# A change to a kernel

A Trainium2 kernel in Tile for eight cores. Each change is traced through the code before it is run; then its result is given, and at the end why.

## The inputs

From the reference program:

~~~python
D_MODEL = 2048
BATCH = 1
SEQ = 256
DEPTH = 2
CHUNK = 64
N_META = 16
N_A_LAYERS = DEPTH // 2
N_B_LAYERS = DEPTH - N_A_LAYERS
SSD_EXPAND = 2
SSD_D_INNER = SSD_EXPAND * D_MODEL
SSD_HEADDIM = 64
SSD_HEADS = SSD_D_INNER // SSD_HEADDIM
SSD_GROUPS = 8
SSD_HEADS_PER_GROUP = SSD_HEADS // SSD_GROUPS
SSD_STATE = 128
SSD_CONV = 4
SSD_CONV_DIM = SSD_D_INNER + 2 * SSD_GROUPS * SSD_STATE
SSD_IN_DIM = SSD_D_INNER + SSD_CONV_DIM + SSD_HEADS
SB_HEAD_DIM = 128
SB_HEADS = D_MODEL // SB_HEAD_DIM
SB_WIDTH = SB_HEADS * SB_HEAD_DIM
Q_BLOCK = 128
FFN_HIDDEN = -(-8 * D_MODEL // (3 * 256)) * 256
EPS = 1e-6
kernel_name = "yoco_ssd_stickbreaking_hybrid"
_drawn_inputs = setup_float32
def setup_float32(seed: int = 0) -> dict:
    key = jax.random.key(0)
    ks = jax.random.split(key, 24)
    f32 = jnp.float32
    def nrm(k, shape, scale):
        return jax.random.normal(k, shape, f32) * scale
    x = nrm(ks[0], (BATCH, SEQ, D_MODEL), 1.0)
    meta_tokens = nrm(ks[1], (N_META, D_MODEL), 1.0)
    norm_mix = 1.0 + nrm(ks[2], (DEPTH, D_MODEL), 0.02)
    norm_ffn = 1.0 + nrm(ks[3], (DEPTH, D_MODEL), 0.02)
    ssd_in_proj = nrm(ks[4], (N_A_LAYERS, D_MODEL, SSD_IN_DIM), D_MODEL ** -0.5)
    ssd_conv_w = nrm(ks[5], (N_A_LAYERS, SSD_CONV, SSD_CONV_DIM), SSD_CONV ** -0.5)
    ssd_conv_b = nrm(ks[6], (N_A_LAYERS, SSD_CONV_DIM), 0.02)
    dt0 = jnp.exp(jax.random.uniform(ks[7], (N_A_LAYERS, SSD_HEADS), f32,
                                     math.log(1e-3), math.log(1e-1)))
    ssd_dt_bias = dt0 + jnp.log(-jnp.expm1(-dt0))
    ssd_a_log = jnp.log(jax.random.uniform(ks[8], (N_A_LAYERS, SSD_HEADS), f32, 1.0, 16.0))
    ssd_d = 1.0 + nrm(ks[9], (N_A_LAYERS, SSD_HEADS), 0.02)
    ssd_norm = 1.0 + nrm(ks[10], (N_A_LAYERS, SSD_D_INNER), 0.02)
    ssd_out_proj = nrm(ks[11], (N_A_LAYERS, SSD_D_INNER, D_MODEL), SSD_D_INNER ** -0.5)
    kv_norm = 1.0 + nrm(ks[12], (D_MODEL,), 0.02)
    w_kv = nrm(ks[13], (D_MODEL, 2 * SB_WIDTH), D_MODEL ** -0.5)
    sb_w_q = nrm(ks[14], (N_B_LAYERS, D_MODEL, SB_WIDTH), D_MODEL ** -0.5)
    sb_w_o = nrm(ks[15], (N_B_LAYERS, SB_WIDTH, D_MODEL), SB_WIDTH ** -0.5)
    ffn_gate_up = nrm(ks[16], (DEPTH, D_MODEL, 2 * FFN_HIDDEN), D_MODEL ** -0.5)
    ffn_down = nrm(ks[17], (DEPTH, FFN_HIDDEN, D_MODEL), FFN_HIDDEN ** -0.5)
    final_norm = 1.0 + nrm(ks[18], (D_MODEL,), 0.02)
    return {"x": x, "meta_tokens": meta_tokens, "norm_mix": norm_mix, "norm_ffn": norm_ffn,
            "ssd_in_proj": ssd_in_proj, "ssd_conv_w": ssd_conv_w, "ssd_conv_b": ssd_conv_b,
            "ssd_dt_bias": ssd_dt_bias, "ssd_a_log": ssd_a_log, "ssd_d": ssd_d,
            "ssd_norm": ssd_norm, "ssd_out_proj": ssd_out_proj, "kv_norm": kv_norm,
            "w_kv": w_kv, "sb_w_q": sb_w_q, "sb_w_o": sb_w_o, "ffn_gate_up": ffn_gate_up,
            "ffn_down": ffn_down, "final_norm": final_norm}
def setup_float32(seed=0):
    import zlib
    import numpy as np
    out = dict(_drawn_inputs(seed))
    spreads = {}
    factors = {'norm_ffn': 3.654,
     'ssd_d': 4.469,
     'ssd_norm': 3.376,
     'kv_norm': 19.421,
     'final_norm': 8.083}
    for name, (base, spread) in spreads.items():
        noise = np.random.default_rng([zlib.crc32(name.encode()), seed]).standard_normal(out[name].shape)
        drawn = base * np.exp(spread * noise) if base else spread * noise
        out[name] = __import__('jax').numpy.asarray(drawn.astype(out[name].dtype))
    for name, factor in factors.items():
        out[name] = (out[name] * factor).astype(out[name].dtype)
    return out
def setup_inputs():
    return {k: jnp.asarray(v).astype(jnp.bfloat16) for k, v in setup_float32(0).items()}
~~~

## The kernel

This version passes the check below. Parts that the changes do not touch are left out, as marked.

~~~python
from contextlib import ExitStack
import ml_dtypes
import numpy as np
import concourse.bass as bass
from concourse import mybir
BF = mybir.dt.bfloat16
FH = mybir.dt.float16
F32 = mybir.dt.float32
AF = mybir.ActivationFunctionType
ALU = mybir.AluOpType
AX = ("core_a", "core_b", "hbm")
GROUPS = [list(range(8))]
EPS = 1e-6
L = 272
HALVES = ((0, 144), (144, 128))
CHUNKS = ((0, 16), (16, 128), (144, 128))
def input_shard_spec():
    return {
# ... lines 19 to 25 left out
        "sb_w_q": (None, None, AX),
        "sb_w_o": (None, None, AX),
# ... lines 28 to 35 left out
        (r > c),
        -(r >= c).astype(np.float32),
        (r < c),
        np.where(r >= c, -1e30, 0.0),
        np.full((128, 128), 1.0 / 2048.0),
        np.full((128, 128), -1.0),
        np.full((128, 128), 1.0),
    ]
    return np.concatenate([np.asarray(m, np.float32) for m in mats], axis=1).astype(
        ml_dtypes.bfloat16
    )
# ... lines 47 to 53 stand in the diff
    wp = es.enter_context(tc.sbuf_pool(name="wp", bufs=1))
    cp = es.enter_context(tc.sbuf_pool(name="cp", bufs=1))
    ap_ = es.enter_context(tc.sbuf_pool(name="act", bufs=1))
    pm = es.enter_context(tc.psum_pool(name="pm", bufs=4))
    pq = es.enter_context(tc.psum_pool(name="pq", bufs=4))
    early = ExitStack()
    tp = early.enter_context(tc.sbuf_pool(name="early", bufs=1))
    def acc():
        return pm.tile([128, 512], F32, name="ps_mm", tag="mm")
    def sm():
# ... lines 64 to 69 stand in the diff
    def dep(later, earlier):
        tc.add_manual_dep(
            later.ins, earlier.ins.name,
            mybir.DependencyInfo(mybir.DependencyClass.Sync, mybir.DependencyReason.DATA),
            reason="weight pacing",
        )
    hist = []
    def wload(dst, src, pace=3):
        d = SP.dma_start(out=dst, in_=src)
        if pace and len(hist) >= pace:
            dep(d, hist[-pace])
        hist.append(d)
    def send(items, stream=0):
        with tc.collective(
            replica_groups=GROUPS, shared_outs=[d for d, _, _ in items], sems=len(items)
        ) as cc:
            incs = []
            for k, (d, s_, dims) in enumerate(items):
                f, r = dims.split(" ", 1)
                pat = f"R {dims} -> S {f} R {r}" if f != "1" else f"R p {r} -> S (R p) {r}"
# ... lines 90 to 102 stand in the diff
    idh = cp.tile([128, 128], FH, name="idh")
    V.tensor_copy(idh[:], cst[:, 0, :])
    IDN, TRI, U, NL, SU, NEG, MEAN, NONE, ONES = (cst[:, i, :] for i in range(9))
    stk = cp.tile([80, 128], BF, name="stk")
    def rows(ap):
        return ap.rearrange("(a p) -> a p", p=128)
    cw, cb = ins["ssd_conv_w"], ins["ssd_conv_b"]
    S.dma_start(out=stk[0:16, :], in_=rows(ins["norm_mix"][0, :]))
    for k in range(4):
        P.dma_start(out=stk[24 + 4 * k : 28 + 4 * k, :], in_=rows(cw[0, k, bass.ds(gpid * 512, 512)]))
    P.dma_start(out=stk[40:44, :], in_=cw[0, :, bass.ds(gpid * 128 + 4096, 128)])
    P.dma_start(out=stk[44:48, :], in_=cw[0, :, bass.ds(gpid * 128 + 5120, 128)])
    S.dma_start(out=stk[16:20, :], in_=ins["norm_ffn"][:, :].rearrange("l (a p) -> (l a) p", p=128))
    S.dma_start(out=stk[20:24, :], in_=rows(ins["ssd_norm"][0, :]))
    S.dma_start(out=stk[48:64, :], in_=rows(ins["kv_norm"][:]))
    S.dma_start(out=stk[64:80, :], in_=rows(ins["norm_mix"][1, :]))
    dtb = cp.tile([128, 8], BF, name="dtb")
    alog = cp.tile([128, 8], BF, name="alog")
    dsk = cp.tile([128, 4], BF, name="dsk")
    S.dma_start(out=dtb[:], in_=ins["ssd_dt_bias"][0:1, :].to_broadcast([128, 8]))
    S.dma_start(out=alog[:], in_=ins["ssd_a_log"][0:1, :].to_broadcast([128, 8]))
    cbr = cp.tile([1, 6, 128], BF, name="cbr")
    P.dma_start(
        out=cbr[:, 0:4, :], in_=cb[0:1, bass.ds(gpid * 512, 512)].rearrange("o (a p) -> o a p", p=128)
    )
    P.dma_start(out=cbr[:, 4, :], in_=cb[0:1, bass.ds(gpid * 128 + 4096, 128)])
    P.dma_start(out=cbr[:, 5, :], in_=cb[0:1, bass.ds(gpid * 128 + 5120, 128)])
    dv = ins["ssd_d"][0:1, :].rearrange("o (i h) -> o h i", h=2)
    with nc.allow_non_contiguous_dma(reason="8 head scalars"):
        P.dma_start(out=dsk[0:64, :], in_=dv[:, 0, :].to_broadcast([64, 4]))
        P.dma_start(out=dsk[64:128, :], in_=dv[:, 1, :].to_broadcast([64, 4]))
    xo = tp.tile([128, 2, 256], BF, name="xo", tag="xe")
    xom = tp.tile([16, 256], BF, name="xom")
    P.dma_start(
        out=xo[:], in_=ins["x"][0, :, bass.ds(gpid * 256, 256)].rearrange("(t p) c -> p t c", p=128)
    )
    P.dma_start(out=xom[:], in_=ins["meta_tokens"][:, bass.ds(gpid * 256, 256)])
    gfin = cp.tile([128, 256], BF, name="gfin")
    P.dma_start(out=gfin[:], in_=ins["final_norm"][:].unsqueeze(0).to_broadcast([128, 256]))
    ip = ins["ssd_in_proj"][0].rearrange("(k p) c -> p k c", p=128)
    w_bc = wp.tile([128, 16, 264], BF, name="w_bc", tag="wbc")
    w_x = wp.tile([128, 16, 512], BF, name="w_x", tag="wx")
    w_z = wp.tile([128, 16, 512], BF, name="w_z", tag="wz")
    SP.dma_start(out=w_bc[:, :, 256:264], in_=ip[:, :, bass.ds(pid * 8 + 10240, 8)])
    for q in range(4):
        ks = slice(4 * q, 4 * q + 4)
        wload(w_x[:, ks, :], ip[:, ks, bass.ds(pid * 512 + 4096, 512)], 0)
    for q in range(2):
        ks = slice(8 * q, 8 * q + 8)
        wload(w_bc[:, ks, 0:128], ip[:, ks, bass.ds(pid * 128 + 8192, 128)], 0)
    for q in range(2):
        ks = slice(8 * q, 8 * q + 8)
        wload(w_bc[:, ks, 128:256], ip[:, ks, bass.ds(pid * 128 + 9216, 128)], 0)
    for q in range(4):
        ks = slice(4 * q, 4 * q + 4)
        wload(w_z[:, ks, :], ip[:, ks, bass.ds(pid * 512, 512)], 0)
    w_out = wp.tile([128, 8, 4, 256], BF, name="w_out")
    wo_ = ins["ssd_out_proj"][0].rearrange("(r i p) c -> p r i c", i=4, p=128)
# ... lines 161 to 178 stand in the diff
        for i in range(5):
            wload(w[:, :, i, :], src[i * 128 : i * 128 + 128])
        wload(w[0:64, :, 5, :], src[640:704])
        return w
    idf = cp.tile([128, 128], F32, name="idf")
    V.tensor_copy(idf[:], IDN)
    onef = cp.tile([8, 128], F32, name="onef")
    V.memset(onef[:], 1.0 / 2048.0)
    onr = cp.tile([1, 144], FH, name="onr")
    V.memset(onr[:], 1.0)
    gv = cp.tile([128, 80], F32, name="gv")
    gssd = cp.tile([128, 4], F32, name="gssd")
    dgd = tp.tile([128, 4, 128], BF, name="dgd")
    dskf = cp.tile([128, 4], F32, name="dskf")
    aneg = cp.tile([128, 8], F32, name="aneg")
    pre = tp.tile([128, 6, L + 3], FH, name="pre")
# ... lines 195 to 225 stand in the diff
            for a in range(2):
                kt = 2 * k2 + a
                cs = slice(kt * 128, kt * 128 + 128)
                o = a * n
                if h == 0:
                    T.transpose(pt[:, o : o + 16], xnm[:, cs], idh[0:16, 0:16])
                    T.transpose(pt[:, o + 16 : o + 144], xn[:, 0, cs], idh[:])
                else:
                    T.transpose(pt[:, o : o + 128], xn[:, 1, cs], idh[:])
            for a in range(2):
                kt = 2 * k2 + a
                o = a * n
                if a:
# ... lines 239 to 245 stand in the diff
    dab = cp.tile([128, 3, 8], F32, name="dab")
    S.activation(aneg[:], alog[:], AF.Exp)
    V.tensor_scalar(aneg[:], aneg[:], -1.0, None, op0=ALU.mult)
    pd = sm()
    for j, (h, t0) in enumerate(((0, 0), (0, 16), (1, 0))):
        for kt in range(16):
            T.matmul(
                pd[:, 8 * j : 8 * j + 8], uT[h][:, kt, t0 : t0 + 128], w_bc[:, kt, 256:264],
                start=(kt == 0), stop=(kt == 15),
            )
    def b3(ap):
        return ap.unsqueeze(1).to_broadcast([128, 3, 8])
    V.tensor_tensor(dtv[:], pd[:, 0:24].rearrange("p (j h) -> p j h", h=8), b3(dtb[:]), op=ALU.add)
    S.activation(dab[:], dtv[:], AF.Abs)
    S.activation(dab[:], dab[:], AF.Exp, scale=-1.0)
    S.activation(dab[:], dab[:], AF.Ln, bias=1.0)
    V.scalar_tensor_tensor(dtv[:], dtv[:], 0.0, dab[:], op0=ALU.max, op1=ALU.add)
    V.tensor_scalar(dt8[:], dtv[:], 0.125, None, op0=ALU.mult)
    V.tensor_tensor(dA[:], dtv[:], b3(aneg[:]), op=ALU.mult)
    dgc = tp.tile([128, 4, 6, 128], BF, name="dgc", tag="dgc")
    for i in (0, 1, 2, 3, 4, 5):
# ... lines 267 to 282 stand in the diff
            vv[j][0:n], bc_heads(dA[0:n, j, :], n, n),
            TRI[0:n, 0:n].unsqueeze(1).to_broadcast([n, 8, n]), op=ALU.mult,
        )
    def decays(j):
        t0, n = CHUNKS[j]
        daxf = dax[j][:].rearrange("p h d -> p (h d)")
        if j > 0:
            pe = sm()
            for i in range(4):
                T.matmul(
                    pe[:, i * n : i * n + n], daxf[0:n, i * 128 : i * 128 + 128], TRI[0:n, 0:n],
                    start=True, stop=True,
                )
            e1[j] = tp.tile([128, 4, n], FH, name=f"e1{j}")
            S.activation(e1[j][:], pe[:, 0 : 4 * n].rearrange("p (i q) -> p i q", q=n), AF.Exp)
        if j < 2:
            p2 = sm()
            T.matmul(p2[0:n, 0:8], U[0:n, 0:n], dA[0:n, j, :], start=True, stop=True)
            e2[j] = tp.tile([128, 8], F32, name=f"e2{j}")
            S.activation(e2[j][0:n, :], p2[0:n, 0:8], AF.Exp)
        dec[j] = tp.tile([128, 8, n], FH, name=f"dec{j}")
        for hh in range(2):
            pseg = sm()
            hs = slice(4 * hh, 4 * hh + 4)
            pv = pseg[0:n, 0 : 4 * n].rearrange("p (h q) -> p h q", q=n)
            T.matmul(pv, U[0:n, 0:n], vv[j][0:n, hs, :], start=True, stop=True)
            S.activation(dec[j][0:n, hs, :], pv, AF.Exp)
        if j == 1:
            nonlocal el
            pl = sm()
            T.matmul(pl[:, 0:512], ONES[0:n, :], daxf[0:n, :], start=True, stop=True)
            el = tp.tile([128, 512], FH, name="el")
            S.activation(el[:], pl[:, 0:512], AF.Exp)
    act = [tp.tile([128, 6, n], FH, name=f"act{h}") for h, (t0, n) in enumerate(HALVES)]
    zg = [tp.tile([128, 4, n], FH, name=f"zg{h}") for h, (t0, n) in enumerate(HALVES)]
    def in_tile(i, h):
        t0, n = HALVES[h]
        ps = acc()
        for kt in range(16):
            w = (
                w_x[:, kt, i * 128 : i * 128 + 128]
                if i < 4
                else w_bc[:, kt, (i - 4) * 128 : (i - 4) * 128 + 128]
            )
            T.matmul(ps[:, 0:n], w, uT[h][:, kt, :], start=(kt == 0), stop=(kt == 15))
        if i % 2:
            S.copy(pre[:, i, 3 + t0 : 3 + t0 + n], ps[:, 0:n])
        else:
            V.tensor_copy(pre[:, i, 3 + t0 : 3 + t0 + n], ps[:, 0:n])
    def silu2(dst, src, n):
        th = tp.tile([128, 144], F32, name="th", bufs=2)
        S.activation(th[:, 0:n], src, AF.Tanh, scale=0.5)
        V.scalar_tensor_tensor(dst, th[:, 0:n], 1.0, src, op0=ALU.add, op1=ALU.mult)
    def conv(i, h):
        t0, n = HALVES[h]
        pc = sm()
        T.matmul(pc[:, 0:n], cbr[:, i, :], onr[:, 0:n], start=True, stop=False)
        for k in range(4):
            T.matmul(
                pc[:, 0:n], dgc[:, k, i, :], pre[:, i, t0 + k : t0 + k + n], start=False, stop=(k == 3)
            )
        silu2(act[h][:, i, :], pc[:, 0:n], n)
    def z_tile(i, h):
        t0, n = HALVES[h]
        ps = acc()
        for kt in range(16):
            T.matmul(
                ps[:, 0:n], w_z[:, kt, i * 128 : i * 128 + 128], uT[h][:, kt, :],
                start=(kt == 0), stop=(kt == 15),
            )
        silu2(zg[h][:, i, :], ps[:, 0:n], n)
    mine_g = [ap_.tile([128, 4, n], FH, name=f"mg{h}") for h, (t0, n) in enumerate(HALVES)]
    recv_g = [ap_.tile([128, 8, 4, n], FH, name=f"rg{h}", tag=f"rg{h}") for h, (t0, n) in enumerate(HALVES)]
    xd, bt, Sst, gt = {}, {}, {}, {}
    for h in range(2):
        gt[h] = tp.tile([128, 4, HALVES[h][1]], F32, name=f"gt{h}")
    def ssd_in(j):
        t0, n = CHUNKS[j]
        h = 0 if j < 2 else 1
        sl = slice(t0 - HALVES[h][0], t0 - HALVES[h][0] + n)
        px = pq.tile([128, 1024], FH, name="px", tag="sm")
        for i in range(4):
            T.transpose(px[0:n, i * 128 : i * 128 + 128], act[h][:, i, sl], idh[:])
        if j < 2:
# ... lines 367 to 375 stand in the diff
        )
        V.tensor_tensor(
            dec[j][0:n], dec[j][0:n],
            cbm[0:n, 0:n].unsqueeze(1).to_broadcast([n, 8, n]), op=ALU.mult,
        )
        if j < 2:
            bt[j] = tp.tile([128, 128], FH, name=f"bt{j}")
            S.copy(bt[j][0:n, :], px[0:n, 512:640])
    def ssd_y(j):
        t0, n = CHUNKS[j]
        h = 0 if j < 2 else 1
        sl = slice(t0 - HALVES[h][0], t0 - HALVES[h][0] + n)
        py = acc()
        for i in range(4):
            T.matmul(
                py[:, i * n : i * n + n], dgd[:, i, :], act[h][:, i, sl],
                start=(i == 0), stop=False, skip_group_check=True,
            )
        if j > 0:
            pof = sm()
            for i in range(4):
                T.matmul(
                    pof[:, i * n : i * n + n], Sst[j - 1][:, i * 128 : i * 128 + 128], act[h][:, 5, sl],
                    start=True, stop=True,
                )
        for hd in range(8):
            po = (hd % 2) * 64
            T.matmul(
                py[po : po + 64, (hd // 2) * n : (hd // 2) * n + n], xd[j][0:n, hd, :], dec[j][0:n, hd, :],
                start=False, stop=True, skip_group_check=True,
            )
# ... lines 407 to 415 stand in the diff
        t0, n = CHUNKS[j]
        xe = tp.tile([128, 8, 64], FH, name="xe", tag="xe", bufs=1)
        P.tensor_tensor(xe[0:n], xd[j][0:n], bc_heads(e2[j][0:n, :], n, 64), op=ALU.mult)
        ps = sm()
        T.matmul(ps[:, 0:512], bt[j][0:n, :], xe[0:n].rearrange("p h d -> p (h d)"), start=True, stop=True)
        Sst[j] = tp.tile([128, 512], FH, name=f"Sst{j}")
        if j == 0:
            V.tensor_copy(Sst[j][:], ps[:, 0:512])
        else:
            P.tensor_tensor(el[:], el[:], Sst[0][:], op=ALU.mult)
# ... lines 426 to 452 stand in the diff
    in_tile(2, 0)
# ... lines 454 to 459 stand in the diff
    for i in (1, 2, 3, 4):
        conv(i, 0)
    in_tile(0, 1)
    conv(5, 0)
    in_tile(1, 1)
    ssd_in(0)
    ssd_in(1)
# ... lines 467 to 499 stand in the diff
            if g is None:
                V.tensor_copy(mh[:, a, :], hout[:, a, :])
            else:
                V.tensor_scalar(mh[:, a, :], hout[:, a, :], gv[:, g + a : g + a + 1], None, op0=ALU.mult)
# ... lines 504 to 536 stand in the diff
            self.wm = wp.tile([128, 16, 2, 64], BF, name=f"w_mix{layer}", tag="wbc")
            self.r3 = [ap_.tile([128, 8, 3, n], FH, name=f"r3{layer}{h}", tag=f"rg{h}") for h, n in enumerate(ns)]
            self.r2 = [ap_.tile([128, 8, 2, n], FH, name=f"r2{layer}{h}", tag=f"r2{h}") for h, n in enumerate(ns)]
            self.r1 = [ap_.tile([64, 8, n], FH, name=f"r1{layer}{h}", tag=f"r1{h}") for h, n in enumerate(ns)]
            self.m3 = [lt.tile([128, 3, n], FH, name="m3", tag=f"m3{h}", bufs=1) for h, n in enumerate(ns)]
            self.m2 = [lt.tile([128, 2, n], FH, name="m2", tag=f"m2{h}", bufs=1) for h, n in enumerate(ns)]
# ... lines 543 to 549 stand in the diff
                self.R = row_scale(self.rs[hf], n)
            R = self.R
            ps = acc()
            if i == 5:
                for kt in range(16):
                    T.matmul(
                        ps[:, 0:n], self.wm[:, kt].rearrange("p s c -> p (s c)"),
                        self.rh[hf][:, kt // 2, kt % 2, :], start=(kt == 0), stop=(kt == 15),
                    )
# ... lines 559 to 565 stand in the diff
                            ps[:, s_ * n : s_ * n + n], w[:, kt, s_, c : c + 128],
                            self.rh[hf][:, kt // 2, kt % 2, :], start=(kt == 0), stop=(kt == 15),
                        )
                g_, u_, m, R1, R2 = ps[:, 0:n], ps[:, n : 2 * n], 128, R[:], R[:]
                dst = self.m3[hf][:, i, :] if i < 3 else self.m2[hf][:, i - 3, :]
            gr = lt.tile([128, 144], F32, name="gr")
            ur = lt.tile([128, 144], F32, name="ur")
            th = lt.tile([128, 144], F32, name="thf")
            V.tensor_tensor(gr[0:m, 0:n], g_, R1, op=ALU.mult)
            S.activation(th[0:m, 0:n], gr[0:m, 0:n], AF.Tanh, scale=0.5)
            V.tensor_tensor(ur[0:m, 0:n], u_, R2, op=ALU.mult)
            V.scalar_tensor_tensor(gr[0:m, 0:n], th[0:m, 0:n], 1.0, gr[0:m, 0:n], op0=ALU.add, op1=ALU.mult)
            V.tensor_tensor(dst, gr[0:m, 0:n], ur[0:m, 0:n], op=ALU.mult)
# ... lines 579 to 591 left out
    h1 = cp.tile([128, 2, L], F32, name="h1", tag="ho")
    rh1, rs1 = stream_tiles("h1", (144, 128), 1)
    def out_proj(hf):
        t0, n = HALVES[hf]
        p2 = []
        for a in range(2):
            ps = acc()
            for r in range(8):
                for i in range(4):
                    T.matmul(
                        ps[:, 0:n], w_out[:, r, i, a * 128 : a * 128 + 128], recv_g[hf][:, r, i, :],
                        start=(r == 0 and i == 0), stop=(r == 7 and i == 3),
                    )
            p2.append(ps[:, 0:n])
# ... lines 606 to 619 stand in the diff
    h2 = cp.tile([128, 2, L], F32, name="h2", tag="he")
    rh2, rs2 = stream_tiles("h2", (144, 128), 2)
    def down0(hf):
        t0, n = HALVES[hf]
        ps = acc()
        ks = list(f0.kpairs(hf))
        for kk, (r, i, m, src) in enumerate(ks):
            for a in range(2):
                T.matmul(
                    ps[:, a * n : a * n + n], w_dn0[0:m, r, i, a * 128 : a * 128 + 128], src,
                    start=(kk == 0 and a == 0), stop=(kk == len(ks) - 1), skip_group_check=True,
                )
        sl = slice(t0, t0 + n)
# ... lines 633 to 658 stand in the diff
            hs = slice(hd * 128, hd * 128 + 128)
            ps = acc()
            for kt in range(16):
                T.matmul(
                    ps[:, 0:n], w_kv[:, kt, 0, hs].bitcast(FH), rh2[hf][:, kt // 2, kt % 2, :],
                    start=(kt == 0), stop=(kt == 15),
                )
            V.tensor_tensor(kT[:, hd, sl], ps[:, 0:n], R[:], op=ALU.mult)
        for hd in range(2):
            hs = slice(hd * 128, hd * 128 + 128)
            ps = acc()
            for kt in range(16):
                T.matmul(
                    ps[:, 0:128], w_qo[:, 0, kt, hs].bitcast(FH),
                    rh2[hf][:, kt // 2, kt % 2, q0 : q0 + 128], start=(kt == 0), stop=(kt == 15),
                )
            V.scalar_tensor_tensor(
                qT[:, hd, hf * 128 : hf * 128 + 128], ps[:, 0:128], 128.0**-0.5, R[:, q0 : q0 + 128],
                op0=ALU.mult, op1=ALU.mult,
            )
        for hd in range(2):
            hs = slice(hd * 128, hd * 128 + 128)
            ps = acc()
            for kt in range(16):
                T.matmul(
                    ps[:, 0:n], w_kv[:, kt, 1, hs].bitcast(FH), rh2[hf][:, kt // 2, kt % 2, :],
                    start=(kt == 0), stop=(kt == 15),
                )
            V.tensor_tensor(vT[:, hd, sl], ps[:, 0:n], R[:], op=ALU.mult)
    def v_tok(hf):
        for j in ((0, 1), (2,))[hf]:
            t0, n = CHUNKS[j]
            pv = pq.tile([128, 1024], FH, name="pv", tag="sm")
            for hd in range(2):
                T.transpose(pv[0:n, hd * 128 : hd * 128 + 128], vT[:, hd, t0 : t0 + n], idh[:])
            V.tensor_copy(vt[0:n, j, :], pv[0:n, 0:256])
    mine_o = [ap_.tile([128, 2, 128], FH, name=f"mo{h}") for h in range(2)]
    recv_o = [ap_.tile([128, 8, 2, 128], FH, name=f"ro{h}", tag=f"rg{h}") for h in range(2)]
    sp, att = {}, {}
    def att_z(hf):
        qs = slice(hf * 128, hf * 128 + 128)
        ab = {}
        pz = {}
        tiles = list(range(hf + 2))
        for j in tiles:
            t0, n = CHUNKS[j]
            pz[j] = sm()
            for hd in range(2):
                T.matmul(
                    pz[j][0:n, hd * 128 : hd * 128 + 128], kT[:, hd, t0 : t0 + n], qT[:, hd, qs],
# ... lines 709 to 714 left out
            s_ = lt.tile([128, 2, 128], FH, name="spt", tag=f"sp{j}{hf}", bufs=1)
# ... lines 716 to 724 left out
    def att_e(hf):
        qs = slice(hf * 128, hf * 128 + 128)
        tiles = list(range(hf + 2))
        for j in reversed(tiles):
            t0, n = CHUNKS[j]
            pE = sm()
            for hd in range(2):
                o_ = pE[0:n, hd * 128 : hd * 128 + 128]
                last = j == tiles[-1]
                T.matmul(o_, kT[:, hd, t0 : t0 + n], qT[:, hd, qs], start=True, stop=False)
                for j2 in tiles[j + 1 :]:
                    m = CHUNKS[j2][1]
                    T.matmul(o_, NONE[0:m, 0:n], sp[hf, j2][0:m, hd, :], start=False, stop=False)
                T.matmul(o_, NL[0:n, 0:n], sp[hf, j][0:n, hd, :], start=False, stop=not last)
                if last:
                    T.matmul(o_, IDN[0:n, 0:n], NEG[0:n, 0:128], start=False, stop=True)
            a_ = lt.tile([128, 2, 128], FH, name="att", tag=f"att{j}", bufs=1)
            S.activation(a_[0:n].rearrange("p h q -> p (h q)"), pE[0:n, 0:256], AF.Exp)
            att[j] = a_
    def att_o(hf):
        tiles = list(range(hf + 2))
        po = acc()
        for hd in range(2):
            for j in reversed(tiles):
                n = CHUNKS[j][1]
# ... lines 750 to 755 left out
    h3 = cp.tile([128, 2, 256], F32, name="h3", tag="ho")
    rh3, rs3 = stream_tiles("h3", (128, 128), 1)
    def w_o(hf):
        p2 = []
        for a in range(2):
            ps = acc()
            for kt in range(16):
                T.matmul(
                    ps[:, 0:128], w_qo[:, 1, kt, a * 128 : a * 128 + 128], recv_o[hf][:, kt // 2, kt % 2, :],
                    start=(kt == 0), stop=(kt == 15),
                )
            p2.append(ps[:, 0:128])
# ... lines 768 to 772 left out
    att_z(0)
    v_tok(0)
    down0(1)
    w_dn1 = load_dn(1)
    att_e(0)
    att_o(0)
    kvq(1)
    att_z(1)
    v_tok(1)
    w_o(0)
# ... lines 783 to 795 stand in the diff
    h3t = cp.tile([128, 2, 256], F32, name="h3t", tag="he")
    for t in range(2):
        pt = sm()
        for a in range(2):
            T.transpose(pt[:, a * 128 : a * 128 + 128], h3[:, a, t * 128 : t * 128 + 128], idf[:])
        S.copy(h3t[:, t, :], pt[:, 0:256])
    recv_f = [ap_.tile([128, 8, 129], F32, name=f"rf{h}", tag=f"h0{h}") for h in range(2)]
    def down1(hf):
        ps = acc()
        ks = list(f1.kpairs(hf))
        for kk, (r, i, m, src) in enumerate(ks):
            T.matmul(ps[:, 0:256], src, w_dn1[0:m, r, i, :], start=(kk == 0), stop=(kk == len(ks) - 1))
        h4 = lt.tile([128, 256], F32, name="h4", bufs=1)
        V.scalar_tensor_tensor(h4[:], ps[:, 0:256], 0.5, h3t[:, hf, :], op0=ALU.mult, op1=ALU.add)
        mf = ap_.tile([128, 129], F32, name=f"mf{hf}")
        jk = lt.tile([128, 256], BF, name="jk", bufs=1)
        S.activation(jk[:], h4[:], AF.Square, accum_out=mf[:, 128:129])
        V.tensor_tensor(mf[:, 0:128].bitcast(BF), h4[:], gfin[:], op=ALU.mult)
        send([(recv_f[hf][:], mf[:], "p c")])
    def final(hf):
        st = lt.tile([128, 1], F32, name="st")
        V.tensor_reduce(
            st[:], recv_f[hf][:, :, 128:129].rearrange("p r o -> p (r o)"),
            axis=mybir.AxisListType.X, op=ALU.add,
        )
        rsqrt(st[:], st[:], 1.0 / 2048.0)
        fo = ap_.tile([128, 8, 256], BF, name="fo", tag=f"rg{hf}")
        V.tensor_scalar(fo[:], recv_f[hf][:, :, 0:128].bitcast(BF), st[:], None, op0=ALU.mult)
        SP.dma_start(out=out[0, hf * 128 : hf * 128 + 128, :], in_=fo[:].rearrange("p r c -> p (r c)"))
    f1.unit(1, 0)
    f1.unit(1, 1)
    f1.unit(1, 2)
    f1.send3(1)
    down1(0)
    f1.unit(1, 3)
    f1.unit(1, 5)
    f1.unit(1, 4)
    f1.send2(1)
# ... lines 834 to 836 left out
~~~

## The check

Each version is built for the chip and then run in the instruction-level simulator with its race detector on. The run must end, and the outputs must be finite and agree with the reference within bounds. A version can fail by a data race, a semaphore race, a deadlock, NaN or inf, wrong values, a read of memory that it has not written, or a refusal by the build. The simulator fills memory that was never written with NaN and refuses most reads of bytes that still belong to an earlier tile. Tile gives a tile its slot at its first write; tiles of one tag take their slots in the order in which the code first writes them, while other ready work may be reordered; a deadlock over slots is found when the kernel is built. The race detector takes semaphore waits and drains, with what follows from them, as order. Queue order serves between TensorE's matmuls and transposes, except in the row-tile case below; on another engine it does not order a compute instruction's write after an earlier compute instruction's read, whatever the distance. It also counts as data races, when nothing orders them, two engines on one PSUM bank and 32-partition quadrant, reads included; two matmuls from different row tiles of one tiling mode into one bank and quadrant; and two Pool instructions in which different Q7 cores both read or both write the same 16 partitions, the cores being counted from each operand's start partition. A wait on an engine's compute instruction covers its earlier compute instructions. Most reads of SBUF or PSUM bytes last written under another tensor's name are refused, padding included.

## Change 1, to the kernel above

~~~diff
--- before.py
+++ after.py
@@ -47,7 +47,7 @@
 def kernel(tc, ins, outs):
     nc = tc.nc
     with ExitStack() as es:
-        es.enter_context(tc.manual_schedule(engines={mybir.EngineType.PE, mybir.EngineType.SP}))
+        es.enter_context(tc.manual_schedule(engines={getattr(mybir.EngineType, e) for e in ("PE", "SP", "Activation", "DVE", "Pool")}))
         _body(tc, nc, ins, outs[0], es)
 def _body(tc, nc, ins, out, es):
     V, S, P, T, SP = nc.vector, nc.scalar, nc.gpsimd, nc.tensor, nc.sync
@@ -64,6 +64,10 @@
         return pq.tile([128, 512], F32, name="ps_sm", tag="sm")
     epst = cp.tile([128, 1], F32, name="epst")
     V.memset(epst[:], EPS)
+    def ln_set():
+        S.preload_act_table_set("natural_log_exp_and_others")
+    def tanh_set():
+        S.preload_act_table_set("exp_and_others")
     def rsqrt(dst, src, scale=1.0):
         S.activation(dst, src, AF.Ln, bias=epst[0 : dst.shape[0], :], scale=scale)
         S.activation(dst, dst, AF.Exp, scale=-0.5)
@@ -90,13 +94,19 @@
                 incs.append(cc.remote_dma_broadcast_einops(d, s_, remote_sem=cc.sems[k], repeat=pat))
             for k, (d, _, _) in enumerate(items):
                 cc.wait_inc(cc.sems[k], incs[k], acquire=[d])
-    pid = SP.partition_id()
-    gpid = P.partition_id()
-    xin = wp.tile([128, 3, 2048], BF, name="xin", tag="wgu2")
+    xin = wp.tile([128, 3, 2048], BF, name="xin", tag="wgu1")
     xm, xt = xin[0:16, 2, :], xin[:, 0:2, :]
     SP.dma_start(out=xt[:, 0, :], in_=ins["x"][0, 0:128, :])
     SP.dma_start(out=xm, in_=ins["meta_tokens"][:, :])
     SP.dma_start(out=xt[:, 1, :], in_=ins["x"][0, 128:256, :])
+    pid = SP.partition_id()
+    gpid = P.partition_id()
+    warm = tp.tile([128, 512], BF, name="warm", tag="sq")
+    V.memset(warm[:], 0.0)
+    pw = sm()
+    for _ in range(14):
+        T.matmul(pw[:], warm[:, 0:128], warm[:], start=True, stop=True)
+    ln_set()
     ctab = nc.inline_tensor(const_table(), name="consts")
     cst = cp.tile([128, 9, 128], BF, name="cst")
     S.dma_start(out=cst[:], in_=ctab[:, :].rearrange("p (a f) -> p a f", f=128))
@@ -161,18 +171,17 @@
     for q in range(4):
         rs = slice(2 * q, 2 * q + 2)
         wload(w_out[:, rs], wo_[:, rs], 3)
-    GC = ((0, 256), (256, 256), (512, 192))
-    def load_gu(layer):
+    GC = ((0, 256), (256, 448))
+    def load_gu(layer, gi):
         src = ins["ffn_gate_up"][layer].rearrange("(k p) c -> p k c", p=128)
-        ws = []
-        for gi, (c0, cn) in enumerate(GC):
-            w = wp.tile([128, 16, 2, cn], BF, name=f"w_gu{layer}{gi}", tag=f"wgu{gi}")
-            for q in range(2):
-                ks = slice(8 * q, 8 * q + 8)
-                wload(w[:, ks, 0, :], src[:, ks, bass.ds(pid * 704 + c0, cn)])
-                wload(w[:, ks, 1, :], src[:, ks, bass.ds(pid * 704 + 5632 + c0, cn)])
-            ws.append(w)
-        return ws
+        c0, cn = GC[gi]
+        w = wp.tile([128, 16, 2, cn], BF, name=f"w_gu{layer}{gi}", tag=f"wgu{gi}")
+        nq = 2 + 2 * gi
+        for q in range(nq):
+            ks = slice(16 // nq * q, 16 // nq * (q + 1))
+            wload(w[:, ks, 0, :], src[:, ks, bass.ds(pid * 704 + c0, cn)])
+            wload(w[:, ks, 1, :], src[:, ks, bass.ds(pid * 704 + 5632 + c0, cn)])
+        return w
     def load_dn(layer):
         w = tp.tile([128, 8, 6, 256], BF, name=f"w_dn{layer}", tag="wdn", bufs=1)
         src = ins["ffn_down"][layer].rearrange("(r f) c -> f r c", f=704)
@@ -195,31 +204,33 @@
     V.memset(pre[:, :, 0:3], 0.0)
     ss0 = cp.tile([128, 3, 2], F32, name="ss0")
     V.memset(ss0[:], 1.0)
-    junk = tp.tile([128, 2, 1024], BF, name="junk", tag="dgc")
+    junk = tp.tile([128, 2048], BF, name="junk", tag="dgc")
     def square_v(dst, src, jk):
         V.scalar_tensor_tensor(jk, src, 1.0, src, op0=ALU.mult, op1=ALU.mult, accum_out=dst)
     def square_s(dst, src, jk):
         S.activation(jk, src, AF.Square, accum_out=dst)
-    for j in (1, 2):
-        square_s(ss0[:, j, 0:1], xt[:, j - 1, 0:1024], junk[:, 0, :])
-        square_v(ss0[:, j, 1:2], xt[:, j - 1, 1024:2048], junk[:, 1, :])
-        if j == 1:
-            square_s(ss0[0:16, 0, 0:1], xm[:, 0:1024], junk[0:16, 0, :])
-            square_v(ss0[0:16, 0, 1:2], xm[:, 1024:2048], junk[0:16, 1, :])
+    SQ = 1408
     r0 = cp.tile([128, 3], F32, name="r0")
+    xn, xnm = xt.bitcast(FH), xm.bitcast(FH)
+    def sq_row(dst, src, n):
+        square_s(dst[:, 0:1], src[:, 0:SQ], junk[0:n, 0:SQ])
+        square_v(dst[:, 1:2], src[:, SQ:], junk[0:n, SQ:])
+    sq_row(ss0[:, 1, :], xt[:, 0, :], 128)
+    sq_row(ss0[0:16, 0, :], xm, 16)
     V.tensor_tensor(r0[:, 0:2], ss0[:, 0:2, 0], ss0[:, 0:2, 1], op=ALU.add)
     rsqrt(r0[:, 0:2], r0[:, 0:2], 1.0 / 2048.0)
+    V.tensor_scalar(xn[:, 0, :], xt[:, 0, :], r0[:, 1:2], None, op0=ALU.mult)
+    V.tensor_scalar(xnm, xm, r0[0:16, 0:1], None, op0=ALU.mult)
+    sq_row(ss0[:, 2, :], xt[:, 1, :], 128)
     V.tensor_tensor(r0[:, 2:3], ss0[:, 2:3, 0], ss0[:, 2:3, 1], op=ALU.add)
     rsqrt(r0[:, 2:3], r0[:, 2:3], 1.0 / 2048.0)
-    xn, xnm = xt.bitcast(FH), xm.bitcast(FH)
-    V.tensor_scalar(xn[:, 0, :], xt[:, 0, :], r0[:, 1:2], None, op0=ALU.mult)
-    V.tensor_scalar(xnm, xm, r0[0:16, 0:1], None, op0=ALU.mult)
-    V.tensor_scalar(xn[:, 1, :], xt[:, 1, :], r0[:, 2:3], None, op0=ALU.mult)
     pst = pq.tile([128, 1024], BF, name="pst", tag="sm")
     T.transpose(pst[:, 0:80], stk[:], IDN[0:80, 0:80])
     V.tensor_copy(gv[:], pst[:, 0:80])
     uT = [tp.tile([128, 16, n], FH, name=f"uT{h}") for h, (t0, n) in enumerate(HALVES)]
     for h in range(2):
+        if h == 1:
+            V.tensor_scalar(xn[:, 1, :], xt[:, 1, :], r0[:, 2:3], None, op0=ALU.mult)
         for k2 in range(8):
             pt = pq.tile([128, 1024], FH, name="pt", tag="sm")
             n = HALVES[h][1]
@@ -239,7 +250,7 @@
                     V.tensor_scalar(uT[h][:, kt, :], pt[:, o : o + n], gv[:, kt : kt + 1], None, op0=ALU.mult)
                 else:
                     S.activation(uT[h][:, kt, :], pt[:, o : o + n], AF.Copy, scale=gv[:, kt : kt + 1])
-    w_gu0 = load_gu(0)
+    w_gu0 = [load_gu(0, 0), load_gu(0, 1)]
     dt8 = cp.tile([128, 3, 8], F32, name="dt8")
     dA = cp.tile([128, 3, 8], FH, name="dA")
     dtv = cp.tile([128, 3, 8], F32, name="dtv")
@@ -267,16 +278,13 @@
         for k in range(4):
             o = 24 + 4 * k + i if i < 4 else 40 + 4 * (i - 4) + k
             V.tensor_scalar(dgc[:, k, i, :], IDN, gv[:, o : o + 1], None, op0=ALU.mult)
-    V.tensor_scalar(dskf[:], dsk[:], 0.5, None, op0=ALU.mult)
-    for i in range(4):
-        V.tensor_scalar(dgd[:, i, :], IDN, dskf[:, i : i + 1], None, op0=ALU.mult)
     V.tensor_scalar(gssd[:], gv[:, 20:24], 0.5, None, op0=ALU.mult)
     def bc_heads(ap, n, w):
         return ap.unsqueeze(2).to_broadcast([n, 8, w])
     dax, vv, dec, e1, e2 = {}, {}, {}, {}, {}
     el = None
     for j, (t0, n) in enumerate(CHUNKS):
-        dax[j] = tp.tile([128, 8, 64], FH, name=f"dax{j}")
+        dax[j] = tp.tile([128, 8, 64], FH, name=f"dax{j}", tag="dax", bufs=2)
         V.tensor_copy(dax[j][0:n], bc_heads(dA[0:n, j, :], n, 64))
         vv[j] = tp.tile([128, 8, n], FH, name=f"vv{j}", tag="vv" if j else "vv0", bufs=1)
         P.tensor_tensor(
@@ -367,9 +375,9 @@
             T.transpose(px[0:n, 512:640], act[h][:, 4, sl], idh[:])
         pcb = sm()
         T.matmul(pcb[0:n, 0:n], act[h][:, 4, sl], act[h][:, 5, sl], start=True, stop=True)
-        cbm = tp.tile([128, 128], FH, name="cbm", bufs=2)
+        cbm = tp.tile([128, 128], FH, name="cbm", bufs=1)
         V.tensor_tensor(cbm[0:n, 0:n], pcb[0:n, 0:n], TRI[0:n, 0:n], op=ALU.mult)
-        xd[j] = tp.tile([128, 8, 64], FH, name=f"xd{j}")
+        xd[j] = tp.tile([128, 8, 64], FH, name=f"xd{j}", tag=f"xd{j % 2}")
         V.tensor_tensor(
             xd[j][0:n], px[0:n, 0:512].rearrange("p (h d) -> p h d", d=64),
             bc_heads(dt8[0:n, j, :], n, 64), op=ALU.mult,
@@ -407,9 +415,9 @@
         pyv = py[:, 0 : 4 * n].rearrange("p (i q) -> p i q", q=n)
         g_ = gt[h][:, :, sl]
         if j > 0:
-            V.tensor_tensor(e1[j][:], e1[j][:], pof[:, 0 : 4 * n].rearrange("p (i q) -> p i q", q=n), op=ALU.mult)
-            V.tensor_tensor(e1[j][:], e1[j][:], pyv, op=ALU.add)
-            V.tensor_tensor(g_, e1[j][:], zg[h][:, :, sl], op=ALU.mult)
+            V.tensor_tensor(g_, e1[j][:], pof[:, 0 : 4 * n].rearrange("p (i q) -> p i q", q=n), op=ALU.mult)
+            V.tensor_tensor(g_, g_, pyv, op=ALU.add)
+            V.tensor_tensor(g_, g_, zg[h][:, :, sl], op=ALU.mult)
         else:
             V.tensor_tensor(g_, pyv, zg[h][:, :, sl], op=ALU.mult)
     def ssd_state(j):
@@ -426,27 +434,21 @@
             V.tensor_tensor(Sst[j][:], el[:], ps[:, 0:512], op=ALU.add)
     def gate_send(h):
         n = HALVES[h][1]
-        sq = tp.tile([128, 4, 144], BF, name="sq", bufs=1)
+        sq = tp.tile([128, 4, 144], BF, name="sq", tag="sq", bufs=1)
         S.activation(sq[:, :, 0:n], gt[h][:], AF.Square)
         pn = sm()
         for i in range(4):
             T.matmul(pn[:, 0:n], MEAN, sq[:, i, 0:n], start=(i == 0), stop=(i == 3))
         rg = tp.tile([128, 144], F32, name="rgn", bufs=1)
+        ln_set()
         rsqrt(rg[:, 0:n], pn[:, 0:n])
+        tanh_set()
         for i in range(4):
             V.scalar_tensor_tensor(
                 mine_g[h][:, i, :], gt[h][:, i, :], gssd[:, i : i + 1], rg[:, 0:n],
                 op0=ALU.mult, op1=ALU.mult,
             )
         send([(recv_g[h][:], mine_g[h][:], "p i c")])
-    hres = cp.tile([128, 2, L], F32, name="hres", tag="he")
-    for a in range(2):
-        pt = pq.tile([128, 1024], BF, name="pt", tag="sm")
-        cs = slice(a * 128, a * 128 + 128)
-        T.transpose(pt[:, 0:16], xom[:, cs], IDN[0:16, 0:16])
-        T.transpose(pt[:, 16:144], xo[:, 0, cs], IDN)
-        T.transpose(pt[:, 144:272], xo[:, 1, cs], IDN)
-        V.tensor_copy(hres[:, a, :], pt[:, 0:L])
     in_tile(0, 0)
     in_tile(1, 0)
     decays(0)
@@ -454,6 +456,10 @@
     decays(1)
     in_tile(3, 0)
     decays(2)
+    tanh_set()
+    V.tensor_scalar(dskf[:], dsk[:], 0.5, None, op0=ALU.mult)
+    for i in range(4):
+        V.tensor_scalar(dgd[:, i, :], IDN, dskf[:, i : i + 1], None, op0=ALU.mult)
     in_tile(4, 0)
     conv(0, 0)
     in_tile(5, 0)
@@ -467,33 +473,38 @@
     in_tile(2, 1)
     in_tile(3, 1)
     ssd_state(0)
+    for i in range(4):
+        z_tile(i, 0)
+    ssd_y(0)
+    ssd_y(1)
     in_tile(4, 1)
     conv(0, 1)
     in_tile(5, 1)
     ssd_state(1)
     for i in (1, 2, 3, 4):
         conv(i, 1)
-    z_tile(0, 0)
+    gate_send(0)
+    z_tile(0, 1)
     conv(5, 1)
-    z_tile(1, 0)
-    z_tile(2, 0)
-    z_tile(3, 0)
-    z_tile(0, 1)
-    ssd_y(0)
-    ssd_y(1)
+    hres = cp.tile([128, 2, L], F32, name="hres", tag="he")
+    for a in range(2):
+        pt = pq.tile([128, 1024], BF, name="pt", tag="sm")
+        cs = slice(a * 128, a * 128 + 128)
+        T.transpose(pt[:, 0:16], xom[:, cs], IDN[0:16, 0:16])
+        T.transpose(pt[:, 16:144], xo[:, 0, cs], IDN)
+        T.transpose(pt[:, 144:272], xo[:, 1, cs], IDN)
+        V.tensor_copy(hres[:, a, :], pt[:, 0:L])
+    z_tile(1, 1)
     ssd_in(2)
-    z_tile(1, 1)
     z_tile(2, 1)
-    gate_send(0)
     z_tile(3, 1)
-    ssd_y(2)
     def stream_tiles(name, ns, sstag):
         rh = [ap_.tile([128, 8, 2, n], BF, name=f"{name}{h}", tag=f"h0{h}") for h, n in enumerate(ns)]
         rs = [ap_.tile([8, n], F32, name=f"{name}ss{h}", tag=f"ss{sstag}{h}") for h, n in enumerate(ns)]
         return rh, rs
     def finish_half(ps2, hf, hin, hout, n, g, rh, rs, scale):
-        sq = lt.tile([128, 2, 144], BF, name="sqh")
-        mh = lt.tile([128, 2, n], BF, name="mh", tag=f"mh{hf}", bufs=1)
+        sq = ap_.tile([128, 2, 144], BF, name="sqh", tag="sqh")
+        mh = ap_.tile([128, 2, n], BF, name="mh", tag=f"mh{hf}")
         for a in range(2):
             V.scalar_tensor_tensor(hout[:, a, :], ps2[a], scale, hin[:, a, :], op0=ALU.mult, op1=ALU.add)
             S.activation(sq[:, a, 0:n], hout[:, a, :], AF.Square)
@@ -504,33 +515,24 @@
         pn = sm()
         for a in range(2):
             T.matmul(pn[0:1, 0:n], ONES[:, 0:1], sq[:, a, 0:n], start=(a == 0), stop=(a == 1))
-        ms = lt.tile([1, n], F32, name="ms", tag=f"ms{hf}", bufs=1)
+        ms = ap_.tile([1, n], F32, name="ms", tag=f"ms{hf}")
         V.tensor_copy(ms[:], pn[0:1, 0:n])
         send([(rh[hf][:], mh[:], "p a c"), (rs[hf][:], ms[:], "1 c")])
-    def row_scale(rs, n):
+    def row_scale(rs, n, tanh=True):
         pn = sm()
         T.matmul(pn[:, 0:n], onef[:], rs[:], start=True, stop=True)
         R = lt.tile([128, n], F32, name="R", tag="R")
+        ln_set()
         rsqrt(R[:], pn[:, 0:n])
+        if tanh:
+            tanh_set()
         return R
-    gate_send(1)
-    early.close()
-    lt = es.enter_context(tc.sbuf_pool(name="late", bufs=2, reuse_waits="tile"))
-    tp = lt
-    w_dn0 = load_dn(0)
     w_kv = wp.tile([128, 16, 2, 256], BF, name="w_kv", tag="wx")
     wk = ins["w_kv"].rearrange("(k p) c -> p k c", p=128)
     for q in range(2):
         ks = slice(8 * q, 8 * q + 8)
         for s_ in range(2):
             wload(w_kv[:, ks, s_, :], wk[:, ks, bass.ds(pid * 256 + s_ * 2048, 256)])
-    w_qo = wp.tile([128, 2, 16, 256], BF, name="w_qo", tag="wz")
-    wq_ = ins["sb_w_q"][0].rearrange("(k p) c -> p k c", p=128)
-    wo2 = ins["sb_w_o"][0].rearrange("(k p) c -> p k c", p=128)
-    for m, src in enumerate((wq_, wo2)):
-        for q in range(2):
-            ks = slice(8 * q, 8 * q + 8)
-            wload(w_qo[:, m, ks], src[:, ks])
     class Ffn:
         def __init__(self, layer, w, rh, rs, ns):
             self.layer, self.w, self.rh, self.rs, self.ns = layer, w, rh, rs, ns
@@ -543,7 +545,7 @@
             self.m1 = [lt.tile([64, n], FH, name="m1", tag=f"m1{h}", bufs=1) for h, n in enumerate(ns)]
         def mix(self):
             for s_ in range(2):
-                V.tensor_copy(self.wm[:, :, s_, :], self.w[2][:, :, s_, 128:192])
+                V.tensor_copy(self.wm[:, :, s_, :], self.w[1][:, :, s_, 384:448])
         def unit(self, hf, i):
             n = self.ns[hf]
             if i == 0:
@@ -559,7 +561,7 @@
                 g_, u_, m, R1, R2 = ps[0:64, 0:n], ps[64:128, 0:n], 64, R[0:64, :], R[64:128, :]
                 dst = self.m1[hf][:]
             else:
-                w, c = self.w[i // 2], (i % 2) * 128
+                w, c = self.w[i >= 2], (i - 2 * (i >= 2)) * 128
                 for s_ in range(2):
                     for kt in range(16):
                         T.matmul(
@@ -606,14 +608,27 @@
         sl = slice(t0, t0 + n)
         finish_half(p2, hf, hres[:, :, sl], h1[:, :, sl], n, 16, rh1, rs1, 1.0)
     out_proj(0)
+    ssd_y(2)
+    gate_send(1)
+    early.close()
+    lt = es.enter_context(tc.sbuf_pool(name="late", bufs=2, reuse_waits="tile"))
+    tp = lt
+    w_dn0 = load_dn(0)
+    w_qo = wp.tile([128, 2, 16, 256], BF, name="w_qo", tag="wz")
+    wq_ = ins["sb_w_q"][0].rearrange("(k p) c -> p k c", p=128)
+    wo2 = ins["sb_w_o"][0].rearrange("(k p) c -> p k c", p=128)
+    for m, src in enumerate((wq_, wo2)):
+        for q in range(2):
+            ks = slice(8 * q, 8 * q + 8)
+            wload(w_qo[:, m, ks], src[:, ks])
     f0 = Ffn(0, w_gu0, rh1, rs1, (144, 128))
-    f0.mix()
     f0.unit(0, 0)
     f0.unit(0, 1)
     out_proj(1)
     f0.unit(0, 2)
     f0.send3(0)
     f0.unit(0, 3)
+    f0.mix()
     f0.unit(0, 5)
     f0.unit(0, 4)
     f0.send2(0)
@@ -633,26 +648,36 @@
         finish_half(
             [ps[:, a * n : a * n + n] for a in range(2)], hf, h1[:, :, sl], h2[:, :, sl], n, None, rh2, rs2, 0.5
         )
+    def scale_kv(k0, k1):
+        for kt in range(k0, k1):
+            V.tensor_scalar(w_kv[:, kt].bitcast(FH), w_kv[:, kt], gv[:, 48 + kt : 49 + kt], None, op0=ALU.mult)
+    def scale_q(k0, k1):
+        for kt in range(k0, k1):
+            S.activation(w_qo[:, 0, kt].bitcast(FH), w_qo[:, 0, kt], AF.Copy, scale=gv[:, 64 + kt : 65 + kt])
     f0.unit(1, 0)
+    scale_kv(0, 4)
     f0.unit(1, 1)
+    w_gu1 = [load_gu(1, 0)]
+    scale_kv(4, 8)
     f0.unit(1, 2)
     f0.send3(1)
     down0(0)
-    for kt in range(16):
-        V.tensor_scalar(w_kv[:, kt].bitcast(FH), w_kv[:, kt], gv[:, 48 + kt : 49 + kt], None, op0=ALU.mult)
-        S.activation(w_qo[:, 0, kt].bitcast(FH), w_qo[:, 0, kt], AF.Copy, scale=gv[:, 64 + kt : 65 + kt])
     f0.unit(1, 3)
+    scale_kv(8, 12)
+    scale_q(0, 8)
     f0.unit(1, 5)
+    scale_kv(12, 16)
+    scale_q(8, 16)
     f0.unit(1, 4)
+    w_gu1.append(load_gu(1, 1))
     f0.send2(1)
-    w_gu1 = load_gu(1)
     kT = lt.tile([128, 2, L], FH, name="kT", bufs=1)
     vT = lt.tile([128, 2, L], FH, name="vT", bufs=1)
     qT = lt.tile([128, 2, 256], FH, name="qT", bufs=1)
     vt = lt.tile([128, 3, 256], FH, name="vt", bufs=1)
     def kvq(hf):
         t0, n = HALVES[hf]
-        R = row_scale(rs2[hf], n)
+        R = row_scale(rs2[hf], n, False)
         sl = slice(t0, t0 + n)
         q0 = 16 if hf == 0 else 0
         for hd in range(2):
@@ -783,13 +808,13 @@
     att_e(1)
     att_o(1)
     f1 = Ffn(1, w_gu1, rh3, rs3, (128, 128))
-    f1.mix()
     f1.unit(0, 0)
     f1.unit(0, 1)
     f1.unit(0, 2)
     f1.send3(0)
     w_o(1)
     f1.unit(0, 3)
+    f1.mix()
     f1.unit(0, 5)
     f1.unit(0, 4)
     f1.send2(0)
~~~

### Trace

1. The hunks in order:
 - `manual_schedule` grows from PE and SP to PE, SP, Activation, DVE and Pool.
 - New `ln_set` and `tanh_set` call `S.preload_act_table_set`.
 - `xin` moves from tag `wgu2` to `wgu1`; `partition_id` reads move later; `warm` (tag `sq`) and 14 matmuls into one `sm()` bank are new.
 - `GC` has two groups (256, 448); `load_gu` loads one group.
 - `junk` becomes flat; `sq_row` splits at 1408; `xn` half 1 is normalised at h == 1.
 - `w_gu0` becomes a list of two loads.
 - `dskf`/`dgd` move later; `dax` gets a shared tag with bufs=2.
 - `cbm` has bufs=1; `xd` gets tags `xd0`/`xd1`.
 - `ssd_y` writes through `g_` instead of `e1`.
 - `sq` gets an explicit tag; table preloads enter `gate_send`; the `hres` block is removed from in front of `in_tile(0, 0)`.
 - The body is reordered: z tiles, `ssd_y(0)`, `ssd_y(1)` and `gate_send(0)` move earlier; `hres` reappears after `conv(5, 1)`.
 - `sqh`, `mh`, `ms` go to `ap_`; `row_scale` gains a flag; `early.close()` moves after `out_proj(0)`, `ssd_y(2)` and `gate_send(1)`.
 - `mix` and `unit` are re-indexed; weight scaling is split; `w_gu1` is loaded in two parts; `mix` calls move.

2. All five engines now keep program order. Any slot wait must therefore be satisfied by instructions that precede it in a consistent order over all queues. PE already kept program order before the change. The tag reuses taken up below are checked on that basis.

3. `xin` is 3*2048*2 = 12288 bytes. Tag `wgu1` is now 16*2*448*2 = 28672 bytes and `wgu0` is 16384, in total 45056. Before, the three tags held 16384+16384+12288 = 45056. The total is equal. `w_gu0[1]` waits for the reads of `xin`, which are squares, scaling and transposes printed before `load_gu(0, 1)`. SP blocks there only until the PE transposes finish, and their inputs were issued earlier on SP. Closed.

4. `warm` is 1024 bytes under `sq`, whose other tile is 4*144*2 = 1152 bytes. It is written by `V.memset` before the 14 matmuls, and its readers come long before `gate_send(0)`. Each matmul writes 512 fp32 columns, one bank, with `start=True`. Nothing reads `pw`. Closed.

5. Is every part of `junk` legal? `junk` has 2048 BF elements, 4096 bytes, below the `dgc` tile's 4*6*128*2 = 6144. Activation uses 0:1408 and DVE 1408:2048, so the two are disjoint. `ss0` is memset to 1.0, so rows 16 and up of column 0 hold finite values for the joint `rsqrt`. `xn` half 1 is scaled after its own statistics. Closed.

6. `dax` with bufs=2: `dax[0]` and `dax[1]` take the two slots, and `dax[2]` needs the slot of `dax[0]`. In `decays(0)` the matmuls on `daxf` stand under `if j > 0` and `if j == 1`, so `dax[0]` is written and never read by them. DVE does not stall. `vv[2]` shares `vv` with `vv[1]`, so Pool waits there until the PE matmuls of `decays(1)`. Those come after `in_tile(0, 0)`, `in_tile(1, 0)`, `decays(0)` and `in_tile(2, 0)`, none of which needs a later Pool instruction in the printed lines. Closed.

7. `xd[2]` takes tag `xd0` from `xd[0]`. The readers of `xd[0]` are `ssd_state(0)` on Pool and `ssd_y(0)` on PE. Both are now before `ssd_in(2)`, so the tag by itself is ordered, provided `ssd_state(0)` can complete. `cbm` with one slot is written and read on DVE before the next chunk. Closed subject to step 8.

8. The moved `hres` block reads `xo`. Its allocation is unchanged: `xo = tp.tile([128, 2, 256], BF, name="xo", tag="xe")`, in the pool `early` with bufs=1. The other user of that tag is in `ssd_state`: `xe = tp.tile([128, 8, 64], FH, name="xe", tag="xe", bufs=1)`. At that point `tp` is still `early`. Both tiles take 1024 bytes, and there is one slot.
 First trip: `xo` gets the slot by its DMA at the start. Second user: `xe` of `ssd_state(0)`, first written by `P.tensor_tensor(xe[0:n], xd[j][0:n], ...)`. That write needs `xo` released, which means all of its accessors done.
 Besides that DMA, the accessors are `T.transpose(pt[:, 16:144], xo[:, 0, cs], IDN)` and `T.transpose(pt[:, 144:272], xo[:, 1, cs], IDN)` for a = 0 and 1. Before the change they preceded `in_tile(0, 0)`. Now they follow `conv(5, 1)`.

9. Is there a cycle? The new order on PE is: `in_tile(3, 1)`; `ssd_state(0)` with `T.matmul(ps[:, 0:512], bt[j][0:n, :], xe[0:n]...)`; z tiles for half 0; `ssd_y(0)`; `ssd_y(1)`; `in_tile(4, 1)`; `conv(0, 1)`; `in_tile(5, 1)`; `ssd_state(1)`; more convs; `gate_send(0)`; `z_tile(0, 1)`; `conv(5, 1)`; then the transposes of `xo`.
 The PE matmul of `ssd_state(0)` reads `xe`. The Pool write of `xe` waits for the slot of `xo`. The slot waits for the `hres` transposes. Those stand behind that same matmul on PE, whose order is fixed by `manual_schedule`.
 Could the scheduler move the transposes up? PE is in the manual set, so no. Could `xe` take another slot? Both declarations give one buffer. The cycle holds.

10. Does a second reuse create the same trouble? `xom` has no tag shared with anything printed, so it is harmless. The tag `he` of `hres` is reused only by `h2` and `h3t`, later. The trouble is limited to `xo`.

11. `ssd_y` with `g_`: `gt[h]` is F32 in SBUF. The multiply by `pof` and the add of `pyv` each have one PSUM input, and the product with `zg` is all SBUF. Each is one legal DVE operand set. `zg[0]` is written by the moved `z_tile(i, 0)` before `ssd_y(0)`. `dgd` is written after `decays(2)`, before any `ssd_y`. Closed.

12. Remaining places. The growth of `ap_` beside `early` is `sqh` 576, `mh` 576+512 and `ms` 576+512, in total 2752 bytes; `dax`, `xd` and `cbm` give back 1024+1024+256 = 2304. The net is +448 bytes; the full total cannot be formed. `mix` reads `w[1]` columns 384:448, the last 64 of 448, and `unit` uses offsets 0, 128 and 256 of it for i = 2, 3, 4. Those match channels 256 to 640. `w_gu1[0]` reuses `wgu0` after `f0.unit(1, 1)`, the last use of `w[0]`; `w_gu1[1]` follows `f0.unit(1, 4)`. `w_kv` in `wx` follows `in_tile(3, 1)`. `wm` in `wbc` follows `in_tile(5, 1)`. All close.

13. The accesses that would free the slot of `xo` are PE transposes, which stand on PE behind the matmul that waits for Pool's write of `xe`, so no other engine can satisfy the wait. The fault of steps 8 and 9 does not depend on timing and is met on every schedule. A slot cycle is found when the kernel is built, ahead of any data comparison. No refusal for an illegal operand was found in the printed lines; the table preload call is the least certain new instruction. The forecast is a deadlock over the single `xe` slot, between `xo` and the `xe` of `ssd_state(0)`.

Verdict before the run: it deadlocks (chance of passing: 3 in 100).

### Result

The version deadlocked.

~~~text
concourse.bass_interp.DeadlockException: Deadlock detected!
Tile xe_770 (needed by I-771, InstTensorTensor from kernel.py::426) is waiting for a slot of tag 'xe' (without tag= or offset=, a tile's tag is its name) of pool 'early' (bufs=1); all of that tag's slots are held by xo_169.
If the tiles on a line above must be live at the same time, raise bufs= for their tag or give some of them another tag.
Core 0, ins I-773, InstMatmult from kernel.py::428 deadlocked waiting for instruction I-771, InstTensorTensor from kernel.py::426 to complete in instruction I-773
Core 0, ins I-775, InstTensorCopy from kernel.py::431 deadlocked waiting for instruction I-773, InstMatmult from kernel.py::428 to complete in instruction I-775
Core 0, ins I-777, InstMatmult from kernel.py::357 deadlocked waiting for instruction I-773, InstMatmult from kernel.py::428 to start in instruction I-777
Core 0, ins I-778, InstMatmult from kernel.py::357 deadlocked waiting for instruction I-777, InstMatmult from kernel.py::357 to start in instruction I-778
Core 0, ins I-779, InstMatmult from kernel.py::357 deadlocked waiting for instruction I-778, InstMatmult from kernel.py::357 to start in instruction I-779
Core 0, ins I-784, InstMatmult from kernel.py::357 deadlocked waiting for instruction I-783, InstMatmult from concourse/kern
~~~

## Trying a fix

Steps 8 and 9 found it: `xe_770`, needed by I-771 at line 426, waits for the one `early` slot held by `xo_169`; matmul I-773 waits on I-771. The `hres` transposes must precede `ssd_state(0)`; moving them costs no bytes, unlike a second slot.

~~~diff
--- before.py
+++ after.py
@@ -473,4 +473,12 @@
     in_tile(2, 1)
     in_tile(3, 1)
+    hres = cp.tile([128, 2, L], F32, name="hres", tag="he")
+    for a in range(2):
+        pt = pq.tile([128, 1024], BF, name="pt", tag="sm")
+        cs = slice(a * 128, a * 128 + 128)
+        T.transpose(pt[:, 0:16], xom[:, cs], IDN[0:16, 0:16])
+        T.transpose(pt[:, 16:144], xo[:, 0, cs], IDN)
+        T.transpose(pt[:, 144:272], xo[:, 1, cs], IDN)
+        V.tensor_copy(hres[:, a, :], pt[:, 0:L])
     ssd_state(0)
     for i in range(4):
@@ -487,12 +495,4 @@
     z_tile(0, 1)
     conv(5, 1)
-    hres = cp.tile([128, 2, L], F32, name="hres", tag="he")
-    for a in range(2):
-        pt = pq.tile([128, 1024], BF, name="pt", tag="sm")
-        cs = slice(a * 128, a * 128 + 128)
-        T.transpose(pt[:, 0:16], xom[:, cs], IDN[0:16, 0:16])
-        T.transpose(pt[:, 16:144], xo[:, 0, cs], IDN)
-        T.transpose(pt[:, 144:272], xo[:, 1, cs], IDN)
-        V.tensor_copy(hres[:, a, :], pt[:, 0:L])
     z_tile(1, 1)
     ssd_in(2)
~~~

The transposes of `xo` now stand on PE ahead of the matmul that reads `xe`, so the slot is free before Pool writes it. No tile or byte is added, and each `pt` is drained by the next DVE copy. The open risk is a fault that the deadlock hid: a later slot wait, or a race in the part after `ssd_state(0)`. Nothing printed shows one. Chance of passing: 83 in 100.

The patched version passed the check.

The run confirms that the deadlock is gone and that nothing behind it fails the check; the patched version was not run on a chip. The patch cures the fault. It gives up the `hres` block's place behind `gate_send(0)` and `conv(5, 1)`, yet leaves it later than before the change. A tag of its own for `xo` would also break the cycle, for 1024 more bytes in `early`, which no run tried.

## Why change 1 failed

Two tiles of one single-slot tag can only follow each other: the second is first written when the last access of the first is done. On an engine in `manual_schedule`, that last access must therefore not stand behind the second tile's first write or behind an instruction that waits for that write, directly or through other engines. The message's line on the tag `xe` with bufs=1 names the slot wait. Before the change the transposes of `xo` stood in front of `in_tile(0, 0)`, ahead of every write of `xe`.

On a chip. The build stops while the instructions are being ordered, so no program exists and nothing reaches a chip.

The trace in hindsight. Steps 8 and 9 decided it, and they hold: two tiles of 1024 bytes each (2*256*2 and 8*64*2) under one single-slot tag, and the order of their users on PE. Step 3 says that the inputs of the PE transposes were issued earlier on SP; that holds for `xin`, but `cst`, from which `idh` is copied, comes by `S.dma_start`. That does not touch the forecast. The 45056 bytes of step 3 and the 2752 less 2304 = 448 of step 12 recount correctly. Step 12 left the full space total open, and step 13 doubted the table-preload call. The patched version has the same tiles, tags and preload calls and passed, which settles both for the check.

To carry over. When a block that holds the last reads of a tile is moved later on an engine that keeps code order, look for the tile that takes its slot next and check that neither that tile's first write nor anything that waits for that write, directly or through other engines, stands earlier on that engine.
